# A change to a kernel

A Trainium2 kernel in raw Bass. Each change is traced through the code before it is run; then its result is given, and at the end why.

## The inputs

From the reference program:

~~~python
D_MODEL = 1024
BATCH = 1
SEQ = 256
DEPTH = 1
MIX = D_MODEL // 2
GM_CHUNK = 128
GM_GROUPS = 4
GM_GW = MIX // GM_GROUPS
CONV_WIDTH = 4
LRU_BLOCKS = 8
LRU_BW = MIX // LRU_BLOCKS
LRU_C = 8.0
N_HEADS = 8
HEAD_DIM = MIX // N_HEADS
N_KV = 2
HPG = N_HEADS // N_KV
CMP_LEN = 32
CMP_STRIDE = 16
SLC_LEN = 64
SLC_TOPN = 8
WIN = 512
Q_BLOCK = 128
NSA_Q = N_HEADS * HEAD_DIM
NSA_KV = N_KV * HEAD_DIM
POOL_WINDOWS = (2, 4, 8, 16)
POOL_GROUPS = len(POOL_WINDOWS)
POOL_GW = MIX // POOL_GROUPS
N_BRANCH = 4
N_GROUPS = 4
EXPERTS_PER_GROUP = 4
N_EXPERTS = N_GROUPS * EXPERTS_PER_GROUP
EXPERT_TOPK = 2
D_EXPERT = D_MODEL // 2
EPS = 1e-6
NEG_INF = -1e30
FORCE_SCORE = 1e6
IN_SPLITS = (MIX, MIX, MIX, MIX, NSA_Q, 6 * NSA_KV, 3 * N_HEADS, MIX, N_BRANCH * D_MODEL)
N_IN = sum(IN_SPLITS)
_gather_bg = jax.vmap(jax.vmap(_gather_blocks))
DEPTH_2 = 2
CHUNK = 64
HEAD_DIM_2 = 64
NORM_EPS = 1e-6
D_RWKV = D_MODEL // 2
N_RWKV_HEADS = D_RWKV // HEAD_DIM_2
D_CONV = D_MODEL // 2
def setup_inputs(seed=0):
    out = dict(first_inputs(seed))
    for name, value in second_inputs(seed + 1).items():
        if name != "x":
            out[name + "_2"] = value
    return out
def setup_inputs(seed=0):
    import zlib
    import numpy as np
    out = dict(_drawn_inputs(seed))
    spreads = {}
    factors = {'gm_norm_g': 8.0,
     'gm_b': 2.703,
     'lru_ba': 8.0,
     'lru_bx': 8.0,
     'cmp_pe': 8.0,
     'pool_scale': 2.914,
     'router_b_expert': 4.842,
     'a_lnx_g_2': 4.844,
     'a_lnx_b_2': 3.607,
     'b_ln_g_2': 3.477,
     'b_ln_b_2': 3.665,
     'c_q_norm_g_2': 7.591,
     'c_k_norm_g_2': 8.0,
     'router_b_group': 8.0}
    for name, (base, spread) in spreads.items():
        noise = np.random.default_rng([zlib.crc32(name.encode()), seed]).standard_normal(out[name].shape)
        drawn = base * np.exp(spread * noise) if base else spread * noise
        out[name] = jnp.asarray(drawn.astype(out[name].dtype))
    for name, factor in factors.items():
        out[name] = (out[name] * factor).astype(out[name].dtype)
    return out
~~~

## The kernel

This version passes the check below. Parts that the changes do not touch are left out, as marked.

~~~python
import numpy as np
import concourse.bass as bass
from concourse import mybir
from contextlib import ExitStack
FP32 = mybir.dt.float32
BF16 = mybir.dt.bfloat16
F32R = mybir.dt.float32r
ACT = mybir.ActivationFunctionType
ALU = mybir.AluOpType
AX = mybir.AxisListType
P = 128
D = 1024
T = 256
KD = D // P
MIX = 512
MT = MIX // P
TT = T // P
UNIT = 2048
UC = UNIT // KD
# ... lines 20 to 37 left out
ARENA = 26368
SIDES_2 = ["gu0", "gu1", "kk0", "kk1", "bo0", "bo1", "conv", "ln1", "ln2"] + ["f"] + [f"hs{n}" for n in range(8)]
SCALE = HD ** -0.5
N_GRP = 4
GRP_STEPS = N_EXP // N_GRP * D_EXP // UC
MOE_STEPS = N_GRP * GRP_STEPS
N_TILES = N_GRP + 1
SPARSE_STEPS = N_TILES * GRP_STEPS
N_SLOT = N_TILES * P
# ... lines 47 to 107 left out
BRANCH = 8
SQUARE = 4
# ... lines 110 to 120 left out
    both = np.stack([g, u], 4).transpose(3, 0, 2, 1, 4, 5).reshape(-1, 2, P, UNIT)
# ... lines 122 to 129 left out
    both = np.stack([g, u], 4).transpose(3, 0, 2, 1, 4, 5).reshape(-1, 2, P, UNIT)
# ... lines 131 to 147 left out
def lay_out(a):
# ... lines 149 to 162 left out
    ab = column_units(a["a_w_in_2"][0])
# ... lines 164 to 203 left out
def build(nc, x, gains, stream, small_1, cmp_w1, small_2, consts, slots, out):
    extra = 3 * (SPARSE_STEPS - MOE_STEPS)
    n_units = stream.shape[0] + extra
    with ExitStack() as ctx:
        def sb(name, shape, dt=FP32):
            return ctx.enter_context(nc.sbuf_tensor(name, shape, dt))
        sems = {}
        def S(name):
            if name not in sems:
                sems[name] = ctx.enter_context(nc.semaphore("s_" + name))
            return sems[name]
        ring = sb("ring", [P, RING, UNIT])
        con = sb("con", [P, W_C])
        with nc.sbuf_tensor("late_1", [P, DEAD_1], F32R) as late_1:
            pass
        sm1 = sb("sm1", [P, W_1])
# ... lines 220 to 229 stand in the diff
        tiny = sb("tiny", [P, 256])
        overflow = sb("overflow", [P, 1], mybir.dt.int32)
        with nc.sbuf_tensor("arena", [P, ARENA], FP32) as arena:
# ... lines 233 to 238 stand in the diff
        with nc.sbuf_tensor("hid_m", [P, 2, 2, 2, P], F32R) as hid_m, nc.sbuf_tensor("place_m", [P, N_GRP, T], F32R) as place_m:
            pass
        hid_2 = sb("hid_2", [P, 2, 2, 2, T], F32R)
        with nc.sbuf_tensor("y_2", [P, 2, D], F32R) as y_2:
            pass
        F = sb("F", [P, TT, D])
        with nc.sbuf_tensor("junk", [P, TT, 2 * D], BF16) as junk:
            pass
        with nc.sbuf_tensor("ST", [P, TT, N_SLOT], F32R) as ST, nc.sbuf_tensor("sil_m", [P, UC], FP32) as sil_m, \
                nc.sbuf_tensor("mid_m", [P, 2, UC], FP32) as mid_m:
            pass
# ... lines 250 to 252 left out
        h_hi, h_lo = h_2[:, 0, :, :], h_2[:, 1, :, :]
        bank = [ctx.enter_context(nc.psum_tensor(f"bank{n}", [P, 512], FP32)) for n in range(8)]
        sums = bank[0:4]
        def C(name):
            a, w = OFF_C[name]
            return con[:, a:a + w]
        def P1(name):
            a, w = OFF_1[name]
            return sm1[:, a:a + w]
# ... lines 262 to 264 left out
        def tiles(ap, n):
            return ap.rearrange("p (m t) -> p m t", m=n)
# ... lines 267 to 301 left out
        v1 = tiles(cut(TT * MIX), TT)
        gates3 = tiles(cut(TT * 24), TT)
        KPE = 2 * 16 + 4
        att_sp = cut(2 * 16 * KPE + 2 * T)
        att_s = tiles(att_sp[:, 0:768], 2)
        att_p = [att_sp[:, 768:1152], att_sp[:, 1152:1536], kvc_flat[:, 0:384]]
# ... lines 308 to 316 stand in the diff
        g_exp, key, one_g, in_g, o1, o2, rest, tmp_8 = (tiles(cut(8), 2) for _ in range(8))
        before = cut(12)
        picked = cut(32).rearrange("p (t g e) -> p t g e", t=2, g=4)
        w_6 = tiles(cut(12), 2)
        over_4, over_1 = cut(4), cut(1)
        def place_of(i):
            return place_m[:, i, :] if i < N_GRP else late_1[:, 4 * MIX:4 * MIX + T]
# ... lines 324 to 360 left out
        hb_a, hb_x, lam_t, lam_z, lam_l, lam_c = (small(20 + 4 * n, 4) for n in range(6))
# ... lines 362 to 368 left out
        ss_p, ss_n, rp, rn, ss_t = small(200, 4), small(204, 2), small(206, 2), small(208, 2), small(210, 2)
        rc, qg8, minus_half = small(212, 6 * N_TILES), small(104, 1), small(244, 1)
# ... lines 371 to 389 left out
        D_UNITS = {"proj": 0, "branch": PROJ_1, "w_out": PROJ_1 + BRANCH, "moe": PROJ_1 + BRANCH + SQUARE}
# ... lines 391 to 438 left out
        FOLLOW = {"moe": "ffn0", "ffn1": "ffn2"}
        def in_order(name, n):
            if n < 3 * STEPS[name]:
                return name, n
            return (FOLLOW[name], n - 3 * STEPS[name]) if name in FOLLOW else None
        TURN0, HI0, H32, n_turn, n_hi, n_32 = {}, {}, {}, 0, 0, 0
# ... lines 445 to 451 stand in the diff
        SUMS = {"moe": ("w_out", "add"), "ffn0": ("moe", "first"), "ab": ("ffn0", "half"), "ffn1": ("ab_out", "whole"),
                "ffn2": ("ffn1", "half"), "c": ("ffn2", "half"), "ffn3": ("c_out", "whole"), "end": ("ffn3", "half")}
        SIDE_BEFORE = {"moe": "po1", "ffn1": "ln2", "c": "ln2", "ffn3": "hs7"}
        BY_TILE = ("ab", "c")
        def turn_bank(name, t, half):
            return (4, 7)[half] if name in BY_TILE else 4 + 2 * t + half
        FIRST_SPLIT = {"moe": "moe", "ffn1": "ffn1", "c": "c", "ffn3": "ffn3"}
        SPLIT_EARLY = {"moe": 2, "ffn1": 2, "c": 1, "ffn3": 2}
        POSTS = [name for name in NORMS if name in SUMS and SUMS[name][1] in ("half", "whole")]
        SCALED = ("proj", "ab", "c")
        WITH_H = ("proj", "c")
        GAIN_POST = {name: len(NORMS) - 1 + n for n, name in enumerate(["ffn0"] + POSTS)}
        def sums_ready(name, t):
            of = SUMS[name][0]
            if name == "ffn0":
                return "scattered", 2 * (N_TILES - 1) + t + 1
            if t == 0:
                return "sums_0", NB[name] - (NB[name] > NB["ffn0"])
            return "unit_used", D_UNITS[of] + (3 * STEPS[of] if of in STEPS else SQUARE)
        def schedule(run_slot, run_mg):
# ... lines 472 to 474 left out
                    if j >= 3:
                        run_slot(2 * (j - 3) + half)
# ... lines 477 to 484 stand in the diff
        block = ctx.enter_context(nc.Block())
        @block.sync
        def _(sp):
            group = []
            def unit_at(u):
                m0 = D_UNITS["moe"]
# ... lines 491 to 495 left out
                if not group:
                    sp.wait_ge(S("route_dve"), AT["over_ok"])
# ... lines 498 to 505 left out
            def load_gain(row, place):
                sp.dma_start(G[:, place, :], gains[row:row + 1, :].to_broadcast([P, D])).then_inc(S(f"gain{place}"), 16)
# ... lines 508 to 513 left out
            sp.dma_start(sm1[:, :], small_1[:, :]).then_inc(S("sm1"), 16)
# ... lines 515 to 522 left out
            for u in range(RING, n_units):
                if u in gain_at:
                    name = gain_at[u]
                    if name != "end":
                        sp.wait_ge(S("hs"), 2 * NB[name])
                        load_gain(NB[name], 1)
                    if name != "moe":
                        sp.wait_ge(S("x_new"), 2 * (NB[name] - 1))
# ... lines 531 to 534 left out
            for t in range(TT):
                sp.wait_ge(S("x_new"), 2 * (NB["end"] - 1) + t + 1)
# ... lines 537 to 539 left out
        def _(pool):
# ... lines 541 to 560 left out
            def pre_power(name, t):
                pool.wait_ge(S("ss_n"), 2 * NB[name] + t + 1)
                power(rn[:, t:t + 1], ss_n[:, t:t + 1], EPS).then_inc(S("rn"), 1)
# ... lines 564 to 567 left out
            pool.wait_ge(S("x_turned"), 4)
            link(pool.memset(att_sp[:, 0:32 * KPE], 0.0))
            pool.memset(rec[:, :, 0:3], 0.0).then_inc(S("zeroed"), 1)
            pool.wait_ge(S("unit_used"), PROJ_SPLIT)
# ... lines 572 to 593 left out
            pool.wait_ge(S("x_turned"), 4 * NB["ab"] + 4)
# ... lines 595 to 601 left out
        def _(act):
# ... lines 603 to 620 left out
            def split(name, n):
                unit = D_UNITS[name] + n
                act.wait_ge(S(f"unit{unit % RING}"), 16 * (unit // RING + 1))
                if PREV[unit] is not None:
                    act.wait_ge(S("unit_used"), PREV[unit] + 1)
                act.activation(w_slot(unit)[:, 0, :], ring[:, unit % RING, :], ACT.Copy).then_inc(S("w_hi"), 1)
# ... lines 627 to 629 left out
            def post_sums(name):
                kind, of = SUMS[name][1], FIRST_SPLIT.get(name)
                for t in range(TT):
# ... lines 633 to 642 left out
                    elif kind == "first":
                        act.wait_ge(S("x_moe"), t + 1)
                        act.activation(junk[:, t, 0:D], X[:, t, :], ACT.Square, scale=1.0 / 32,
# ... lines 646 to 652 stand in the diff
                        turned_in(name, t)
                        pre_sums(name, t)
                    if of and t == 0 and SPLIT_EARLY[name] < 2:
                        split(of, 1)
            def pre_sums(name, t):
                if name == "proj":
                    act.wait_ge(S(("x", "x2")[t]), 16)
                else:
                    act.wait_ge(S("x_new"), 2 * (NB[name] - 1) + t + 1)
                act.activation(SQ[:, 4 * t:4 * t + 4, :] if name == "proj" else tiles(junk[:, t, D:2 * D], 4),
                               tiles(X[:, t, :], 4), ACT.Square, scale=1.0 / 32,
                               accum_out=ss_n[:, t:t + 1]).then_inc(S("ss_n"), 1)
            def turned_in(name, t):
                tok = slice(t * P, (t + 1) * P)
                for half in range(2):
                    ks, src = slice(4 * half, 4 * half + 4), tiles(bank[turn_bank(name, t, half)][:, :], 4)
                    act.wait_ge(S("x_turned"), 4 * NB[name] + 2 * t + half + 1)
                    if name == "ab":
                        act.activation(H[:, ks, tok], src, ACT.Copy).then_inc(S("h_32"), 1)
                    else:
                        act.activation(h_hi[:, ks, tok], src, ACT.Copy).then_inc(S("h_hi"), 1)
# ... lines 674 to 704 left out
            act.activation(v_rstd, v_ss, ACT.Sqrt, bias=C("eps")[:, 0:1], scale=1.0 / MIX).then_inc(S("v_sums"), 1)
# ... lines 706 to 718 left out
            def weights_out(n):
# ... lines 720 to 723 left out
                act.activation(att_t[:, n % 2, 0:w], bank[2 + n % 2][:, 0:w], ACT.Copy).then_inc(S("pt_free"), 1)
            def run_mg(j, half):
# ... lines 726 to 733 left out
                if j == 2:
                    act.wait_ge(S("lam_dve"), AT["lam_abs"])
                    act.activation(lam_z, lam_t, ACT.Exp, scale=-1.0).then_inc(S("lam_act"), 1)
                    act.wait_ge(S("lam_dve"), AT["lam_u"])
                    act.activation(lam_l, lam_t, ACT.Ln).then_inc(S("lam_act"), 1)
# ... lines 739 to 755 left out
                if j == 13:
                    act.wait_ge(S("lam_dve"), AT["log_a"])
                    act.activation(th_i[:, :, :], th_r[:, :, :], ACT.Tanh).then_inc(S("tanh_l"), 1)
                    act.activation(th_r[:, :, :], th_r[:, :, :], ACT.Exp).then_inc(S("decay"), 1)
                if j == 15:
                    act.wait_ge(S("lam_dve"), AT["e_ok"])
                    act.activation(e_b[:, :, :], e_b[:, :, :], ACT.Sqrt).then_inc(S("e_root"), 1)
            def run_slot(n):
                if n < N_SLOTS:
                    exp(n)
                if 2 <= n < N_SLOTS + 2:
# ... lines 767 to 773 stand in the diff
                def split_at(n):
# ... lines 775 to 803 stand in the diff
                        act.wait_ge(S("route_dve"), AT["rc_ok"])
                    act.wait_ge(S("unit_used"), m0 + place_A("moe", s) + 2)
                    act.activation(sil_m[:, :], bank[4][:, 0:UC], ACT.Silu, scale=rc[:, 6 * i + 4:6 * i + 5]).then_inc(S("m_silu"), 1)
# ... lines 807 to 809 left out
                    act.activation(hid_m[:, s % 2, :, 0, :], tiles(bank[5][:, 0:T], 2), ACT.Copy).then_inc(S("m_hi"), 1)
                    if s == 2:
                        act.wait_ge(S("route_pe"), AT["placed"])
                        act.activation(place_m[:, 0:2, :], tiles(bank[0][:, :], 2), ACT.Copy)
                        act.activation(place_m[:, 2:4, :], tiles(bank[1][:, :], 2), ACT.Copy)
                        act.activation(place_of(N_GRP), bank[2][:, 0:T], ACT.Copy).then_inc(S("route_act"), 1)
# ... lines 816 to 824 left out
            def gated(name):
# ... lines 826 to 830 left out
                def silu(s, t):
                    if s == 0:
                        act.wait_ge(S("rn"), 2 * NB[name] + t + 1)
                    if t == 0:
                        act.wait_ge(S("gu_0"), GU0[name] + s + 1)
                    else:
                        act.wait_ge(S("unit_used"), D_UNITS[name] + place_A(name, s) + 2)
                    act.activation(sil[:, t, :], bank[4 + t][:, 0:UC], ACT.Silu, scale=rn[:, t:t + 1]).then_inc(S("silu"), 1)
                def hid_in(s, ts):
                    act.wait_ge(S("hid_turned"), TURN0[name] + s + ts.start + 1)
                    tok = slice(P * ts.start, P * ts.stop)
                    act.activation(hid_2[:, s % 2, :, 0, tok], tiles(bank[6][:, :], 2)[:, :, tok], ACT.Copy).then_inc(S("hid_hi"), 1)
# ... lines 843 to 883 left out
            for n in range(2):
                act.wait_ge(S("side_full"), SI[f"gu{n}"] + 1)
                act.activation(gup[:, 2 * n:2 * n + 2, :], tiles(bank[7][:, :], 2), ACT.Copy).then_inc(S("side_free"), 1)
# ... lines 887 to 901 left out
            act.activation(bh_tok, bank[3][:, :], ACT.Copy, scale=-1.0).then_inc(S("tok_ok"), 1)
# ... lines 903 to 921 left out
            for c in range(TT):
                act.wait_ge(S("rw_full"), 3 * c + 1)
                act.activation(rw_r, bank[4 * c][:, :], ACT.Copy).then_inc(S("rw_r"), 1)
                make_diags(DIAG_RUNS[3 * c])
                act.wait_ge(S("rw_full"), 3 * c + 2)
                act.activation(rw_u, bank[4 * c + 1][:, :], ACT.Copy).then_inc(S("rw_u"), 1)
# ... lines 928 to 932 left out
            act.activation(gn_rs, gn_sum, ACT.Sqrt, bias=C("eps")[:, 1:2], scale=1.0 / HD).then_inc(S("gn_root"), 1)
# ... lines 934 to 939 left out
            act.activation(e_mean, bank[7][:, 0:T], ACT.Copy, scale=1.0 / MIX).then_inc(S("side_free"), 1)
# ... lines 941 to 955 left out
            for n in range(4):
                split_ahead("c", n, C_SPLIT)
                evac(f"c{8 + n}", f_v[:, :, n * UC:(n + 1) * UC], ACT.Copy, scale=0.5)
                if n == 2:
                    act.wait_ge(S("f_dve"), AT["f_abs"])
                    act.activation(fe[f_rows, :], fa[f_rows, :], ACT.Exp, scale=-1.0).then_inc(S("f_act"), 1)
                if n == 3:
                    act.wait_ge(S("f_dve"), AT["f_one"])
                    act.activation(fl[f_rows, :], fa[f_rows, :], ACT.Ln).then_inc(S("f_act"), 1)
            def turned_out(n):
                act.wait_ge(S("side_full"), SI[f"hs{n}"] + 1)
# ... lines 967 to 1009 left out
        def _(dve):
# ... lines 1011 to 1049 left out
            def gained(name, t):
                if t == 0:
                    dve.wait_ge(S("gain1"), 16 * (NB[name] + 1))
                if t == 0 and name == "ffn0":
                    dve.wait_ge(S("scattered"), 2 * N_TILES)
                if name in SCALED:
                    dve.wait_ge(S("rn"), 2 * NB[name] + t + 1)
                    ins = dve.scalar_tensor_tensor(F[:, t, :], X[:, t, :], rn[:, t:t + 1], G[:, 1, :], ALU.mult, ALU.mult)
                else:
                    ins = dve.tensor_tensor(F[:, t, :], X[:, t, :], G[:, 1, :], ALU.mult)
                ins.then_inc(S("hs"), 1)
            def turned_in(name, t):
                tok = slice(t * P, (t + 1) * P)
                for half in range(2):
# ... lines 1064 to 1066 left out
                    dve.wait_ge(S("h_hi"), HI0[name] + 2 * t + half + 1)
                    dve.tensor_tensor(h_lo[:, ks, tok], src, h_hi[:, ks, tok].bitcast(FP32), ALU.subtract).then_inc(S("h_lo"), 1)
# ... lines 1069 to 1079 left out
            dve.wait_ge(S("sm1"), 16)
# ... lines 1081 to 1085 left out
            dve.tensor_tensor(lam_t, lam_d, P1("lam"), ALU.max).then_inc(S("lam_dve"), 1)
# ... lines 1087 to 1178 left out
            def lam_1():
                dve.wait_ge(S("lam_act"), AT["lam_z"])
                dve.tensor_scalar(lam_t, lam_z, 1.0, None, ALU.add).then_inc(S("lam_dve"), 1)
            def lam_2():
                dve.wait_ge(S("lam_act"), AT["lam_l"])
# ... lines 1184 to 1241 left out
            for n in range(4):
                if n == 3:
                    link(dve.tensor_scalar(SQ[:, :, :], SQ[:, :, :], 0.5, None, ALU.mult))
                for half in range(2):
                    unit = 2 * n + half
                    dve.wait_ge(S("unit_used"), D_UNITS["branch"] + unit + 1)
                    for b in range(2):
# ... lines 1249 to 1254 left out
                            dve.wait_ge(S("br_free"), 2 * unit + b + 1)
                            dve.scalar_tensor_tensor(SQ[:, d0:d0 + 2, :], H[:, d0:d0 + 2, :], 0.5, SQ[:, d0:d0 + 2, :],
                                                     ALU.mult, ALU.add).then_inc(S("merged"), 1)
# ... lines 1258 to 1278 stand in the diff
            def const_4(name):
                return C(name).unsqueeze(1).to_broadcast([P, 2, N_GRP])
            def first_top(dst, src, top):
# ... lines 1282 to 1284 left out
                return dve.tensor_tensor(dst, key, bc(k_max, 4), ALU.is_equal)
            def sparse():
                m0, places = D_UNITS["moe"], 3 * SPARSE_STEPS
# ... lines 1288 to 1301 stand in the diff
                        dve.wait_ge(S("y_hi"), 2 * i + half + 1)
                        dve.tensor_tensor(y_2[:, 1, d], bank[6 + half][:, :], y_2[:, 0, d].bitcast(FP32), ALU.subtract)\
                           .then_inc(S("y_lo"), 1)
                def add_back(i, t):
                    dve.wait_ge(S("scattered"), 2 * i + t + 1)
# ... lines 1307 to 1319 stand in the diff
                link(dve.tensor_reduce(g_max, gl, AX.X, ALU.max))
                first_top(one_g, gl, g_max).then_inc(S("route_dve"), 1)
                dve.tensor_tensor(g_exp, gl, bc(g_max, 4), ALU.subtract).then_inc(S("route_dve"), 1)
                dve.wait_ge(S("route_dve"), AT["one_g"])
                link(dve.tensor_tensor(tmp_8, one_g, const_4("grp_at"), ALU.mult))
                link(dve.tensor_reduce(g_ofs, tmp_8, AX.X, ALU.add))
                for t in range(TT):
                    ins = dve.tensor_tensor(picked[:, t, :, :], lg[:, t, 4:20].rearrange("p (g e) -> p g e", g=4),
                                            one_g[:, t, :].unsqueeze(2).to_broadcast([P, 4, 4]), ALU.mult)
# ... lines 1329 to 1332 left out
                dve.wait_ge(S("route_pe"), AT["ranked"])
                dve.tensor_copy(before, bank[5][:, 0:12]).then_inc(S("route_dve"), 1)
                dve.wait_ge(S("route_dve"), AT["rank_read"])
# ... lines 1336 to 1347 left out
                dve.tensor_tensor(w2, m2, m1, ALU.subtract).then_inc(S("route_dve"), 1)
# ... lines 1349 to 1351 left out
                dve.wait_ge(S("route_act"), AT["rt_e"] + 1)
# ... lines 1353 to 1356 left out
                link(dve.tensor_tensor(w1, w1, rn, ALU.mult))
# ... lines 1358 to 1360 left out
                dve.tensor_tensor(w_6[:, :, 0:4], o1, o2, ALU.add)
                dve.tensor_copy(w_6[:, :, 4:6], bc(rn, 2)).then_inc(S("route_dve"), 1)
                link(dve.tensor_scalar(over_4, before[:, 8:12], float(P), None, ALU.is_gt))
# ... lines 1364 to 1373 stand in the diff
                    dve.wait_ge(S("m_silu"), s + 1)
                    e = 6 * i + j // 2
                    dve.scalar_tensor_tensor(mid_m[:, s % 2, :], bank[4][:, UC:2 * UC], rc[:, e:e + 1], sil_m[:, :], ALU.mult, ALU.mult)\
# ... lines 1377 to 1380 left out
                    dve.tensor_tensor(hid_m[:, s % 2, :, 1, :], tiles(bank[5][:, 0:T], 2), hid_m[:, s % 2, :, 0, :].bitcast(FP32),
                                      ALU.subtract).then_inc(S("m_lo"), 1)
# ... lines 1383 to 1393 left out
            def gated(name):
# ... lines 1395 to 1403 left out
                def hid_left(s, ts):
# ... lines 1405 to 1407 left out
                    dve.tensor_tensor(hid_2[:, s % 2, :, 1, tok], tiles(bank[6][:, :], 2)[:, :, tok],
                                      hid_2[:, s % 2, :, 0, tok].bitcast(FP32), ALU.subtract).then_inc(S("hid_done"), 1)
# ... lines 1410 to 1434 left out
            def shift(n):
                dve.wait_ge(S("proj_free"), GI[f"ab{n}"] + 1)
# ... lines 1437 to 1455 left out
            dve.tensor_tensor(e_p[:, :, :], cum_l[:, :, :], lw[:, :, :], ALU.subtract).then_inc(S("logs"), 1)
# ... lines 1457 to 1518 left out
            for c in range(TT):
                for p in range(4):
                    for par in range(2):
                        job = 8 * c + 2 * p + par
                        dve.wait_ge(S("gram_full"), job + 1)
                        dve.tensor_tensor(gram[:, 8 * c + 4 * par + p, :, :], tiles(bank[par + 2 * (p % 2)][:, :], 4),
                                          tiles(C("gram"), 4), ALU.mult).then_inc(S("gram_free"), 1)
# ... lines 1526 to 1603 left out
            def scaled_out(n):
# ... lines 1605 to 1607 left out
                if n >= 2:
                    dve.wait_ge(S("side_full"), SI[f"hs{n - 2}"] + 1)
# ... lines 1610 to 1620 left out
            def forget_2():
                dve.wait_ge(S("f_act"), AT["f_exp"])
                dve.tensor_scalar(fa[s, :], fe[s, :], 1.0, None, ALU.add).then_inc(S("f_dve"), 1)
            def forget_3():
                dve.wait_ge(S("f_dve"), AT["f_one"])
# ... lines 1626 to 1629 left out
                dve.wait_ge(S("f_act"), AT["f_log"])
# ... lines 1631 to 1648 left out
            def fox_slot(n):
                if n < N_FOX:
# ... lines 1651 to 1654 left out
                    dve.tensor_tensor(fat_s[:, b, :], bank[b][:, 0:384], C("mask3"), ALU.add).then_inc(S("fsc_free"), 1)
# ... lines 1656 to 1684 left out
        def _(pe):
# ... lines 1686 to 1699 left out
            def x_turn(name, t):
                pe.wait_ge(S("hs"), 2 * NB[name] + t + 1)
                for half in range(2):
# ... lines 1703 to 1708 left out
                    ins.then_inc(S("x_turned"), 1)
# ... lines 1710 to 1714 left out
            def split_channels(ps, name, n):
# ... lines 1716 to 1718 left out
                ins.then_inc(S("unit_used"), 1)
            def split_tokens(ps, name, n, ts=range(TT)):
# ... lines 1721 to 1726 left out
                if t == TT - 1:
                    ins.then_inc(S("unit_used"), 1)
# ... lines 1729 to 1743 left out
            def unit_channels(ps, w, halves=(0, 1)):
                for c in halves:
                    ins = project(ps[:, c * T:(c + 1) * T], lambda k: w[:, k, c * P:(c + 1) * P])
                if c == 1:
                    ins.then_inc(S("unit_used"), 1)
            def half_unit(name, half):
                n = FULL[name][1] - 1
                if half == 0:
                    unit_channels(group_begin(name), unit_ready(n), (0,))
                else:
# ... lines 1754 to 1760 stand in the diff
            keep_busy(16)
            pe.wait_ge(S("h_lo"), 4)
            for name in ("u0", "u1", "v0", "v1", "ga0", "ga1", "re0", "re1", "q0", "q1", "kvc"):
                (split_tokens if name[0] == "v" else split_channels)(group_begin(name), "proj", FULL[name][1] - 1)
            pe.wait_ge(S("con"), 16)
            for c, kind in enumerate("sw"):
                n = FULL[f"v{kind}"][1] - 1
                ps, w = group_begin(f"k{kind}"), split_ready("proj", n)
                halves(ps[:, 0:T], lambda a, k: w[a][:, k, 0:P], h_hi, h_lo, KD).then_inc(S("part_full"), 1)
                ps, w = group_begin(f"v{kind}"), unit_ready(n)
                pe.wait_ge(S("h_32"), 4)
                project_tokens(ps, lambda k: w[:, k, P:2 * P], P).then_inc(S("unit_used"), 1)
# ... lines 1773 to 1779 left out
            pe.wait_ge(S("sm1"), 16)
# ... lines 1781 to 1898 left out
            for n, y in ((0, u), (1, gate), (2, yc), (3, yd)):
                pe.wait_ge(S(ready[n][0]), ready[n][1])
                for half in range(2):
# ... lines 1902 to 1911 left out
                    ins.then_inc(S("unit_used"), 1)
            def square(name, src, then):
                def part(t, n):
                    tok, half = slice(t * P, (t + 1) * P), (n % 2) * UC
                    w = unit_ready(D_UNITS[name] + n)
# ... lines 1917 to 1920 left out
                for n in range(SQUARE):
                    ins = part(0, n)
                ins.then_inc(S("sums_0"), 1)
                for n in range(SQUARE):
                    part(1, n).then_inc(S("unit_used"), 1)
                    if n == 1:
# ... lines 1927 to 1949 stand in the diff
                pe.matmul(bank[5][:, 0:4], earlier, one_g[:, 0, :], start=True, stop=True)
                pe.matmul(bank[5][:, 4:8], earlier, one_g[:, 1, :], start=True, stop=False)
                pe.matmul(bank[5][:, 4:8], ones, one_g[:, 0, :], start=False, stop=True)
                pe.matmul(bank[5][:, 8:12], ones, one_g[:, 0, :], start=True, stop=False)
                pe.matmul(bank[5][:, 8:12], ones, one_g[:, 1, :], start=False, stop=True).then_inc(S("route_pe"), 1)
                def gather(i, n):
                    at = 2 * P * (i // 2) if i < N_GRP else N_SLOT - 2 * P
                    for k in range(2):
                        d = slice((2 * n + k) * P, (2 * n + k + 1) * P)
                        for t in range(TT):
                            if i == 0 and n == 0 and k == 0:
                                pe.wait_ge(S("slots_ok"), t + 1)
                                pe.wait_ge(S("f_lo"), t + 1)
# ... lines 1963 to 1966 left out
                def gate_up(s, half):
# ... lines 1968 to 1976 left out
                    ins.then_inc(S("unit_used"), 1)
                def down(s):
# ... lines 1979 to 1989 left out
                    ins.then_inc(S("unit_used"), 1)
                def turn(s):
# ... lines 1992 to 1994 left out
                    for f in range(2):
                        ins = pe.transpose(bank[5][:, f * P:(f + 1) * P], mid_m[:, s % 2, f * P:(f + 1) * P], C("ident"))
                    ins.then_inc(S("m_turned"), 1)
                def scatter(i):
                    pe.wait_ge(S("y_lo"), 2 * i + 2)
                    if i == 0:
# ... lines 2001 to 2007 stand in the diff
                                ins = pe.matmul(sums[2 * t + half][:, :], place_of(i)[:, t * P:(t + 1) * P],
                                                y_2[:, a, 512 * half:512 * half + 512], start=(a == 0), stop=(a == 1))
                        ins.then_inc(S("scattered"), 1)
                keep_busy(6)
                for n in range(4):
                    gather(0, n)
                pe.wait_ge(S("gat_lo"), 4)
                for s in range(SPARSE_STEPS):
# ... lines 2016 to 2023 stand in the diff
                        for n in range(N_TILES):
                            for t in range(TT):
                                ins = pe.matmul(bank[7][:, 6 * n:6 * n + 6], ST[:, t, n * P:(n + 1) * P].bitcast(FP32), w_6[:, t, :],
                                                start=(t == 0), stop=(t == TT - 1))
                        ins.then_inc(S("route_pe"), 1)
                    gate_up(s, 1)
                    if s == 1:
                        pe.wait_ge(S("route_dve"), AT["rc_ok"])
                    if j == 1 and i:
                        pe.wait_ge(S("y_lo"), 2 * i)
                    if s:
# ... lines 2035 to 2040 stand in the diff
                                                   ST[:, t, n * P:(n + 1) * P].bitcast(FP32), C("ident"))
                        ins.then_inc(S("route_pe"), 1)
# ... lines 2043 to 2049 left out
                scatter(N_TILES - 1)
                x_turn("ffn0", 0)
            def gated(name, then):
                u0, g0, last = D_UNITS[name], GU0[name], STEPS[name] - 1
                turns = [TURN0[name]]
                def gate_up(s, t):
# ... lines 2056 to 2058 left out
                    for j in range(2):
# ... lines 2060 to 2062 left out
                        if s == 0:
                            pe.wait_ge(S("h_lo"), HI0[name] + 2 * t + j + 1)
                        for k in range(4):
                            x_hi, x_lo = (x[:, 4 * j + k, t * P:(t + 1) * P] for x in (h_hi, h_lo))
                            first, end = j == 0 and k == 0, j == 1 and k == 3
# ... lines 2068 to 2070 left out
                        if t == 1:
                            ins.then_inc(S("unit_used"), 1)
# ... lines 2073 to 2102 left out
                for s in range(1, last + 1):
# ... lines 2104 to 2106 left out
                    if s < last:
                        down_ready(s - 1, range(0, 2))
                        down_tile(s - 1, 0)
                        down_tile(s - 1, 1).then_inc(S("unit_used"), 1)
# ... lines 2111 to 2116 left out
                down_tile(last - 1, 1).then_inc(S("unit_used"), 1)
                down_ready(last, range(1, 2))
                down_tile(last, 1).then_inc(S("unit_used"), 1)
# ... lines 2120 to 2133 left out
            pe.wait_ge(S("h_32"), H32["ab"] + 2)
# ... lines 2135 to 2138 left out
            pe.wait_ge(S("h_32"), H32["ab"] + 4)
            for n in (6, 0):
                ab_unit_tile(n, 1).then_inc(S("unit_used"), 1)
# ... lines 2142 to 2161 left out
            def head_sums(name, src, ready, count):
                ps = side_begin(name)
                pe.wait_ge(S(ready), count)
                pe.matmul(ps[:, :], C("head1"), src, start=True, stop=True).then_inc(S("side_full"), 1)
# ... lines 2166 to 2342 left out
            def gate_quarter(j):
# ... lines 2344 to 2346 left out
                for n in range(12 * late, 12 * late + 12):
                    wp, x = ((0, h_hi), (1, h_hi), (0, h_lo))[n // KD]
# ... lines 2349 to 2412 left out
~~~

## The check

Each version is built for the chip and then run in the instruction-level simulator with its race detector on. The run must end, and the outputs must be finite and agree with the reference within bounds. A version can fail by a data race, a semaphore race, a deadlock, NaN or inf, wrong values, a read of memory that it has not written, or a refusal by the build. The simulator fills memory that was never written with NaN and refuses most reads of bytes that still belong to an earlier tile. The race detector takes semaphore waits and drains, with what follows from them, as order. Queue order serves between TensorE's matmuls and transposes, except in the row-tile case below; on another engine it does not order a compute instruction's write after an earlier compute instruction's read, whatever the distance. It also counts as data races, when nothing orders them, two engines on one PSUM bank and 32-partition quadrant, reads included; two matmuls from different row tiles of one tiling mode into one bank and quadrant; and two Pool instructions in which different Q7 cores both read or both write the same 16 partitions, the cores being counted from each operand's start partition. A wait on an engine's compute instruction covers its earlier compute instructions. Most reads of SBUF or PSUM bytes last written under another tensor's name are refused, padding included.

## Change 1, to the kernel above

~~~diff
--- before.py
+++ after.py
@@ -220,10 +220,10 @@
         sm2 = sb("sm2", [P, W_2])
         X = sb("X", [P, TT, D])
         G = sb("G", [P, 2, D])
-        with nc.sbuf_tensor("f_lo", [P, TT, D], F32R) as f_lo:
+        with nc.sbuf_tensor("f_hi", [P, TT, D], F32R) as f_hi:
             pass
         H = sb("H", [P, KD, T])
-        with nc.sbuf_tensor("f_hi", [P, TT, D], F32R) as f_hi:
+        with nc.sbuf_tensor("f_lo", [P, TT, D], F32R) as f_lo:
             pass
         SQ = sb("SQ", [P, KD, T])
         rstd = sb("rstd", [P, T])
@@ -233,6 +233,8 @@
             pass
         w_a = sb("w_a", [P, SPLIT, 2, UNIT], F32R)
         with nc.sbuf_tensor("xg", [P, 2, 2, KD, P], F32R) as xg:
+            pass
+        with nc.sbuf_tensor("h_route", [P, KD, T], FP32) as h_route:
             pass
         h_2 = sb("h_2", [P, 2, KD, T], F32R)
         w_b = sb("w_b", [P, SLOTS - SPLIT, 2, UNIT], F32R)
@@ -308,9 +310,7 @@
         keys_2 = tiles(att_sp[:, 32 * KPE:32 * KPE + 2 * T], 2)
         kpe = att_sp[:, 0:32 * KPE].rearrange("p (c l n) -> p c l n", c=2, l=16)
         v_junk = SQ[:, 4:8, :].rearrange("p k t -> p (k t)")
-        w_r2 = late_1[:, 0:2 * KD * 20].rearrange("p (a k n) -> p a k n", a=2, k=KD)
         slot_no = sm1[:, MIX:MIX + N_SLOT]
-        lg_t = sm1[:, 3 * MIX:3 * MIX + T]
         cut = Carve(sm1, 4 * MIX, 3 * MIX + T)
         lg = tiles(cut(40), 2)
         g_max, k_max, rank, slot, g_ofs, m1, m2, w1, w2, g_sum = (cut(2) for _ in range(10))
@@ -445,7 +445,7 @@
         for name in ("proj", "moe", "ffn0", "ab", "ffn1", "ffn2", "c", "ffn3"):
             TURN0[name], HI0[name], H32[name] = n_turn, n_hi, n_32
             n_turn += STEPS.get(name, -1) + 1 if name != "moe" else 0
-            n_hi += 0 if name == "ab" else 4
+            n_hi += 0 if name in ("ab", "moe") else 4
             n_32 += 4 if name in ("proj", "ab", "c") else 0
         NORMS = ["proj", "moe", "ffn0", "ab", "ffn1", "ffn2", "c", "ffn3", "end"]
         NB = {name: n for n, name in enumerate(NORMS)}
@@ -477,8 +477,8 @@
             for n in range(26, N_SLOTS + 3):
                 run_slot(n)
         AT = {}
-        for steps in (("one_g", "rt_1", "rank_read", "rt_2", "w_6", "over_ok", "rc_ok"), ("lg_full", "lg_turned", "ranked", "rc_full", "placed"),
-                      ("lg_t", "rt_e", "rt_e", "place_ok"), ("lam_abs", "lam_u", "log_a", "e_ok"), ("lam_z", "lam_l"),
+        for steps in (("one_g", "rt_1", "rank_read", "rt_2", "w_6", "over_ok", "rc_ok"), ("lg_0", "lg_1", "ranked", "rc_full", "placed"),
+                      ("rt_e", "rt_e", "place_ok"), ("lam_abs", "lam_u", "log_a", "e_ok"), ("lam_z", "lam_l"),
                       ("f_abs", "f_one"), ("f_exp", "f_log")):
             for n, step in enumerate(steps):
                 AT.setdefault(step, n + 1)
@@ -646,7 +646,14 @@
                                        accum_out=ss_p[:, 2 * t:2 * t + 1]).then_inc(S("ss_f"), 1)
                     if name == "end":
                         continue
-                    if name in SCALED:
+                    if name == "moe":
+                        pre_sums(name, t)
+                        act.wait_ge(S("hs"), 2 * NB["moe"] + t + 1)
+                        act.activation(f_hi[:, t, :], F[:, t, :], ACT.Copy).then_inc(S("f_hi"), 1)
+                        act.wait_ge(S("x_turned"), 4 * NB["moe"] + 2 * t + 1)
+                        act.activation(h_route[:, 0:4, t * P:(t + 1) * P], tiles(bank[turn_bank("moe", t, 0)][:, :], 4), ACT.Copy)\
+                           .then_inc(S("x_route"), 1)
+                    elif name in SCALED:
                         pre_sums(name, t)
                         turned_in(name, t)
                     else:
@@ -767,7 +774,6 @@
                     weights_out(n - 2)
             schedule(run_slot, run_mg)
             act.wait_ge(S("merged"), 4)
-            act.activation(w_r2[:, 0, :, :], P1("w_route").rearrange("p (k n) -> p k n", k=KD), ACT.Copy).then_inc(S("wr_hi"), 1)
             post_sums("moe")
             def sparse():
                 m0, places = D_UNITS["moe"], 3 * SPARSE_STEPS
@@ -775,29 +781,23 @@
                     split(*(("moe", n) if n < places else ("ffn0", n - places)))
                 def gather_hi(i, n):
                     act.wait_ge(S("gathered"), 4 * max(i - 1, 0) + n + 1)
-                    src = bank[n][:, :].rearrange("p (k b c) -> p k b c", k=2, b=2)
-                    bufs = range(2) if i == 0 else (i % 2,)
-                    for b in bufs:
-                        half = b if i == 0 else int(i > 2)
-                        ins = act.activation(xg[:, b, 0, 2 * n:2 * n + 2, :], src[:, :, half, :], ACT.Copy)
-                    ins.then_inc(S("gat_hi"), 1)
+                    src = bank[n][:, :].rearrange("p (k b c) -> p k b c", k=2, b=2)[:, :, int(i in (1, 3, 4)), :]
+                    act.activation(xg[:, i % 2, 0, 2 * n:2 * n + 2, :], src, ACT.Copy).then_inc(S("gat_hi"), 1)
                 def y_high(i):
                     act.wait_ge(S("unit_used"), m0 + place_D("moe", GRP_STEPS * (i + 1) - 1) + 1)
                     for half in range(2):
                         act.activation(y_2[:, 0, 512 * half:512 * half + 512], bank[6 + half][:, :], ACT.Copy).then_inc(S("y_hi"), 1)
-                act.wait_ge(S("unit_used"), D_UNITS["w_out"] + SQUARE)
-                for t in range(TT):
-                    act.activation(f_hi[:, t, :], F[:, t, :], ACT.Copy).then_inc(S("f_hi"), 1)
-                act.wait_ge(S("route_pe"), AT["lg_full"])
-                act.activation(lg_t[0:20, :], bank[7][0:20, 0:T], ACT.Copy).then_inc(S("route_act"), 1)
                 split_at(2)
                 act.wait_ge(S("route_dve"), AT["rt_1"])
                 act.activation(g_exp, g_exp, ACT.Exp).then_inc(S("route_act"), 1)
                 act.wait_ge(S("route_dve"), AT["rt_2"])
                 act.activation(w2, w2, ACT.Exp).then_inc(S("route_act"), 1)
+                act.activation(sil_m[:, 0:1], C("ones")[:, 0:1], ACT.Silu)
                 for n in range(4):
                     gather_hi(0, n)
                 split_at(3)
+                for n in range(4):
+                    gather_hi(1, n)
                 for s in range(SPARSE_STEPS):
                     i, j = s // GRP_STEPS, s % GRP_STEPS
                     if s == 0:
@@ -1258,21 +1258,34 @@
                         elif n:
                             dve.wait_ge(S("br_free"), 2 * unit + b + 1)
                             link(dve.tensor_tensor(SQ[:, d0:d0 + 2, :], SQ[:, d0:d0 + 2, :], H[:, d0:d0 + 2, :], ALU.add))
+            def route_in(t):
+                if t == 1:
+                    low_tokens(0)
+                dve.wait_ge(S("x_turned"), 4 * NB["moe"] + 2 * t + 2)
+                dve.tensor_copy(h_route[:, 4:8, t * P:(t + 1) * P], tiles(bank[turn_bank("moe", t, 1)][:, :], 4))\
+                   .then_inc(S("x_route_2"), 1)
+                if t == 1:
+                    low_tokens(1)
+            def low_tokens(t):
+                if t == 0:
+                    dve.wait_ge(S("unit_used"), D_UNITS["w_out"] + SQUARE)
+                dve.wait_ge(S("f_hi"), t + 1)
+                dve.tensor_tensor(f_lo[:, t, :], F[:, t, :], f_hi[:, t, :].bitcast(FP32), ALU.subtract).then_inc(S("f_lo"), 1)
             def norms(name):
                 of = FIRST_SPLIT.get(name)
                 for t in range(TT):
                     if of and t < SPLIT_EARLY[name]:
                         split(of, t)
                     sums_in(name, t)
-                    if name != "end":
+                    if name == "moe":
+                        gained(name, t)
+                        route_in(t)
+                    elif name != "end":
                         gained(name, t)
                         turned_in(name, t)
                     if of and t == 0 and SPLIT_EARLY[name] < 2:
                         split(of, 1)
             dve.wait_ge(S("merged"), 4)
-            dve.wait_ge(S("wr_hi"), 1)
-            dve.tensor_tensor(w_r2[:, 1, :, :], P1("w_route").rearrange("p (k n) -> p k n", k=KD),
-                              w_r2[:, 0, :, :].bitcast(FP32), ALU.subtract).then_inc(S("wr_lo"), 1)
             norms("moe")
             def bc(x, n):
                 return x.unsqueeze(2).to_broadcast([P, 2, n])
@@ -1288,14 +1301,10 @@
                 def split_at(n):
                     split(*(("moe", n) if n < places else ("ffn0", n - places)))
                 def gather_lo(i, n):
-                    dve.wait_ge(S("gat_hi"), 4 * max(i - 1, 0) + n + 1)
-                    src = bank[n][:, :].rearrange("p (k b c) -> p k b c", k=2, b=2)
-                    bufs = range(2) if i == 0 else (i % 2,)
-                    for b in bufs:
-                        half = b if i == 0 else int(i > 2)
-                        ins = dve.tensor_tensor(xg[:, b, 1, 2 * n:2 * n + 2, :], src[:, :, half, :],
-                                                xg[:, b, 0, 2 * n:2 * n + 2, :].bitcast(FP32), ALU.subtract)
-                    ins.then_inc(S("gat_lo"), 1)
+                    dve.wait_ge(S("gat_hi"), 4 * i + n + 1)
+                    src = bank[n][:, :].rearrange("p (k b c) -> p k b c", k=2, b=2)[:, :, int(i in (1, 3, 4)), :]
+                    dve.tensor_tensor(xg[:, i % 2, 1, 2 * n:2 * n + 2, :], src, xg[:, i % 2, 0, 2 * n:2 * n + 2, :].bitcast(FP32),
+                                      ALU.subtract).then_inc(S("gat_lo"), 1)
                 def y_low(i):
                     for half in range(2):
                         d = slice(512 * half, 512 * half + 512)
@@ -1307,13 +1316,10 @@
                     for half in range(2):
                         d = slice(512 * half, 512 * half + 512)
                         dve.tensor_tensor(X[:, t, d], sums[2 * t + half][:, :], X[:, t, d], ALU.add).then_inc(S("x_part"), 1)
-                for t in range(TT):
-                    dve.wait_ge(S("f_hi"), t + 1)
-                    dve.tensor_tensor(f_lo[:, t, :], F[:, t, :], f_hi[:, t, :].bitcast(FP32), ALU.subtract).then_inc(S("f_lo"), 1)
-                dve.wait_ge(S("route_pe"), AT["lg_turned"])
                 dve.wait_ge(S("rn"), 2 * NB["moe"] + 2)
                 for t in range(TT):
-                    ins = dve.scalar_tensor_tensor(lg[:, t, :], bank[6][:, 20 * t:20 * t + 20], rn[:, t:t + 1], P1("b_route"),
+                    dve.wait_ge(S("route_pe"), AT[f"lg_{t}"])
+                    ins = dve.scalar_tensor_tensor(lg[:, t, :], bank[2 * t][:, 0:20], rn[:, t:t + 1], P1("b_route"),
                                                    ALU.mult, ALU.add)
                 link(ins)
                 gl = lg[:, :, 0:4]
@@ -1364,10 +1370,12 @@
                 link(dve.tensor_tensor(over_4, over_4, C("grp_no"), ALU.mult))
                 link(dve.tensor_reduce(over_1, over_4, AX.X, ALU.add))
                 dve.tensor_copy(overflow[:, :], over_1).then_inc(S("route_dve"), 1)
+                for n in range(4):
+                    gather_lo(1, n)
+                dve.wait_ge(S("route_pe"), AT["rc_full"])
+                dve.tensor_copy(rc, bank[7][:, 0:6 * N_TILES]).then_inc(S("route_dve"), 1)
                 split_at(2)
                 split_at(3)
-                dve.wait_ge(S("route_pe"), AT["rc_full"])
-                dve.tensor_copy(rc, bank[7][:, 0:6 * N_TILES]).then_inc(S("route_dve"), 1)
                 dve.wait_ge(S("route_dve"), AT["rc_ok"])
                 for s in range(SPARSE_STEPS):
                     i, j = s // GRP_STEPS, s % GRP_STEPS
@@ -1754,7 +1762,7 @@
                     unit_channels(bank[5 + GI[name] % 2], ring[:, n % RING, :].rearrange("p (k n) -> p k n", k=KD), (1,))
             def keep_busy(count):
                 for _ in range(count):
-                    pe.matmul(bank[0][:, 0:P], C("ident"), C("ident"), start=True, stop=True)
+                    pe.matmul(bank[1][:, 0:P], C("ident"), C("ident"), start=True, stop=True)
             pe.wait_ge(S("con_id"), 16)
             for t in range(TT):
                 x_turn("proj", t)
@@ -1927,23 +1935,21 @@
                         x_turn(then, 0)
             pe.wait_ge(S("merged"), 4)
             square("w_out", SQ, "moe")
-            keep_busy(6)
+            route_w = P1("w_route").rearrange("p (k n) -> p k n", k=KD)
+            def logits(t):
+                pe.wait_ge(S("x_route"), t + 1)
+                pe.wait_ge(S("x_route_2"), t + 1)
+                for k in range(KD):
+                    ins = pe.matmul(bank[2 * t][:, 0:20], h_route[:, k, t * P:(t + 1) * P], route_w[:, k, :],
+                                    start=(k == 0), stop=(k == KD - 1))
+                ins.then_inc(S("route_pe"), 1)
+            logits(0)
+            keep_busy(2)
             x_turn("moe", 1)
+            keep_busy(2)
+            logits(1)
             def sparse():
                 m0 = D_UNITS["moe"]
-                keep_busy(3)
-                pe.wait_ge(S("h_lo"), HI0["moe"] + 4)
-                pe.wait_ge(S("wr_lo"), 1)
-                for a, (wp, x) in enumerate(((0, h_hi), (1, h_hi), (0, h_lo))):
-                    for k in range(KD):
-                        ins = pe.matmul(bank[7][0:20, 0:T], w_r2[:, wp, k, :], x[:, k, :], start=(a == 0 and k == 0),
-                                        stop=(a == 2 and k == KD - 1))
-                ins.then_inc(S("route_pe"), 1)
-                keep_busy(3)
-                pe.wait_ge(S("route_act"), AT["lg_t"])
-                for t in range(TT):
-                    ins = pe.transpose(bank[6][:, 20 * t:20 * t + 20], lg_t[0:20, t * P:(t + 1) * P], C("ident")[0:20, 0:20])
-                ins.then_inc(S("route_pe"), 1)
                 keep_busy(8)
                 pe.wait_ge(S("route_dve"), AT["one_g"])
                 earlier, ones = C("gram")[:, 0:P], C("ones")
@@ -2001,7 +2007,7 @@
                         pe.wait_ge(S("route_act"), AT["place_ok"])
                     if i:
                         pe.wait_ge(S("x_part"), 4 * i)
-                        pe.wait_ge(S("gat_lo"), 4 * min(i + 1, N_TILES - 1))
+                        pe.wait_ge(S("gat_lo"), 4 * min(i + 2, N_TILES))
                     for t in range(TT):
                         for half in range(2):
                             for a in range(2):
@@ -2016,8 +2022,8 @@
                     i, j = s // GRP_STEPS, s % GRP_STEPS
                     if s:
                         pe.wait_ge(S("m_ok"), s)
-                    if j == 0 and i >= 2:
-                        pe.wait_ge(S("gat_lo"), 4 * i)
+                    if j == 0 and i:
+                        pe.wait_ge(S("gat_lo"), 4 * (i + 1))
                     gate_up(s, 0)
                     if s == 0:
                         pe.wait_ge(S("route_dve"), AT["w_6"])
@@ -2035,6 +2041,7 @@
                         down(s - 1)
                     turn(s)
                     if s == 1:
+                        pe.wait_ge(S("gat_lo"), 8)
                         for n in range(N_TILES):
                             for t in range(TT):
                                 ins = pe.transpose(bank[n // 2][:, (n % 2) * T + t * P:(n % 2) * T + (t + 1) * P],
~~~

### Trace

1. Hunks in order.
 - Allocation: `f_hi` now lies over `H` and `f_lo` over `SQ` (2048 fp32 each). `h_route` [P,8,256] FP32 joins `xg` at the start of `h_2`.
 - `w_r2` and `lg_t` go.
 - `n_hi` skips "moe". The `AT` names become `lg_0`, `lg_1`, and `lg_t` leaves the ACT list.
 - ACT `post_sums("moe")` writes `f_hi` and `h_route[:, 0:4]`, with semaphore `x_route`. The `wr_hi` copy goes.
 - ACT `sparse`: one `xg` buffer per `gather_hi`, a one-column Silu into `sil_m`, and `gather_hi(1, n)`.
 - DVE: `route_in`, `low_tokens`, `gather_lo(1, n)`, logits read from banks 0 and 2, and the `rc` copy placed before the splits.
 - PE: `keep_busy` on bank 1, `logits(t)` into bank 2t, and new `gat_lo` thresholds.

2. `f_hi` over `H`: is `H` still being read? DVE's last reads of it are the `merged` instructions at n = 3, with four increments. ACT runs `act.wait_ge(S("merged"), 4)` before `post_sums("moe")`. PE's branch work was waited for by DVE through `unit_used` before those merges. No reader remains.

3. `f_lo` over `SQ`: `square("w_out", SQ, "moe")` reads `SQ` as PE operand until its last `part(1, 3)`. `low_tokens(0)` waits `unit_used >= D_UNITS["w_out"] + SQUARE`, which is the increment of that last part. `low_tokens(1)` follows on DVE. Could this wait deadlock? It sits in `route_in(1)`. PE after part(1,1) runs `x_turn("moe", 0)`, which needs only `hs` = 3 from `gained("moe", 0)`, then parts 2 and 3. `gained(0)` precedes the wait in DVE's queue, so PE reaches the increment.

4. Same-engine reads on DVE: `low_tokens(t)` reads `F[:, t]`, which DVE wrote in `gained`. The Trainium skill, on VectorE's DRAIN, says queue order does not make such a read safe. `low_tokens(0)` comes after `route_in(0)`'s wait for `x_turned` 4+2 = 6, and `low_tokens(1)` after `x_turned` 8. PE issued those only after `hs` 3 and 4, so the writes are complete.

5. `h_route` lies over `h_hi`, last used in the projection. ACT waits `x_turned` 4+2t+1 and DVE waits 4+2t+2. PE's projection matmuls precede these turns and PE completes matmuls in order. Writes are split: ACT takes k 0..3 from banks 4 (t=0) and 6 (t=1), DVE takes k 4..7 from banks 5 and 7. Two engines never share a bank here. All 8 k are written under the name `h_route` before `logits(t)` passes `x_route >= t+1` and `x_route_2 >= t+1`.

6. `logits(t)` overwrites `sums[2t]`. For t=0, bank 0 held w_out sums, read by DVE in `sums_in` before `hs` = 3. PE's wait on `x_route_2` = 1 covers it. For t=1, `x_route_2` = 2 covers bank 2. Operand shapes: lhsT [128,128], rhs [128,20], output [128,20], all fp32. `start=(k == 0)` and `stop=(k == 7)` form one group per bank. `keep_busy(2)` hits bank 1, whose sums were read in the same `sums_in(0)`, so bank 0's logits survive. `keep_busy(8)` also uses bank 1 while DVE may read banks 0 and 2. The 16 at the start precede the other PE work. `keep_busy(6)` precedes `gather(0, n)` on PE, where bank 1 holds nothing awaited. Any call in omitted lines cannot be judged.

7. `route_w` is `P1("w_route")`, now read later than before. PE waits `sm1` 16. Printed writers of the dead part of sm1 are `slot_no` (512..1151), the carve from 1792, and `late_1` 2048..2303. `OFF_1` is not printed. `P1("b_route")` is read by DVE at the same stage. The place tile is written only after `placed`. Removing `w_r2` removes a write at 0..319. Nothing printed touches `w_route`.

8. DVE logits: route_pe 1 and 2 match `lg_0`, `lg_1`; ranked 3, rc_full 4, placed 5 match PE's remaining increments. Is bank 2 written while bank 0 is read? They are different banks. `rn` is waited to 2·1+2 = 4. ACT list: exp 1, exp 2, place_ok 3, which matches three increments, and `AT["rt_e"] + 1` is 2.

9. `HI0`: proj 0, moe 4, ffn0 4. "moe" no longer increments `h_hi` or `h_lo`, so ffn0's first wait for `h_lo` is 5, which is its own first increment. `x_turned` still advances by four for "moe".

10. `gat_hi`/`gat_lo` counts. PE gathers pairs: `gathered` 4 for tiles 0 and 1, then 8, 12, 16 by `max(i - 1, 0)`. `gather_hi(1, n)` waits n+1 and takes half 1. Tile 2 takes half 0, tile 3 half 1, and tile 4 half 1 of the pair at slot 384. `gat_hi` after tile i is 4(i+1), and DVE waits 4i+n+1. Before tile 1's gate_up PE waits `gat_lo` 8, and for tile 4 it waits 20. `scatter(1)` waits 12, `scatter(3)` 20, `scatter(4)` 20. Each shows the next tile left banks 0..3.

11. `scatter(0)` has no `gat_lo` wait. At s = 1 the transposes write banks 0..2 after `pe.wait_ge(S("gat_lo"), 8)`, so tile 1's evacuation of all four banks is over, and the scatter comes later on PE.

12. `xg[:, 0]` lies on the 8 KiB of `h_route`. `gather_hi(0, n)` waits `gathered`, a PE increment later than both `logits`, so their reads are complete. `xg[:, 1]` is first written by gather 1 and read by PE only after `gat_lo` 8. `gather_lo(0, n)` must be in omitted lines.

13. Deadlock check: PE at s=0 does `gate_up(0, 0)`, then waits `w_6` and gives `rc_full`. DVE gives `w_6` and `over_ok`, then `gather_lo(1)`, needing ACT `split_at(3)` and `gather_hi(1)`. `split_at(3)` needs a unit load, and `gather_hi(1, n)` needs `gathered`. DVE then waits `rc_full`, for which `gate_up(0, 0)` needs the early split. PE's wait for `rc_ok` and `gat_lo` 8 at s=1 comes after `rc_full`. `split_at(2)` and `(3)` on DVE follow `rc_full`, while `gate_up(1, 0)` and `gate_up(1, 1)` come later on PE. No cycle appears.

14. The dummy Silu writes `sil_m[:, 0:1]` from SBUF, over bytes of `junk[:, 1, 512:]`. ACT wrote `junk` itself. The preceding wait on `rt_2` depends on `rn` and hence on ACT's sums. The later real `sil_m` write follows `gathered`/`gat_lo` traffic. Input `ones` is loaded constant data, and the output is legal.

15. Values: an fp32 product replaces a three-term split, so routing is no coarser. Space does not grow, because `h_route` fits under `h_2`'s 16 KiB.

16. Weighing: no printed line yields a fault. The riskiest new access is `f_lo` over `SQ`, closed by the wait on `D_UNITS["w_out"] + SQUARE`. Next come the logits in banks 0 and 2, closed by `x_route_2`. The remaining doubt rests on hidden `keep_busy` calls and the place of `w_route`. The forecast is a pass.

Verdict before the run: it passes the check (chance of passing: 82 in 100).

### Result

The version failed with a data race.

~~~text
PsumBankConflict: PSUM bank conflict (core 0): Activation READ(bank0) and the earlier DVE READ(bank0) both use PSUM bank 0, partitions 0-31, and nothing orders them: the earlier instruction is DVE instruction #364 and engine Activation is only synchronized with DVE instructions through #359.
Prior Instruction I-3999 : DVE TensorTensor wait:S[s_gat_hi]>=1 out=[dt.float32r@xg_set+1024:[[4096, 128], [1, 256]]] in=[dt.float32@bank0_set:[[512, 128], [256, 2], [1, 128]], dt.float32@xg_set:[[4096, 128], [1, 256]]] op=AluOpType.subtract  update:S[s_gat_lo]++1
Current Instruction I-1477 : ACT Activation wait:S[s_gathered]>=1 out=[dt.float32r@xg_set+2048:[[4096, 128], [1, 256]]] in=[dt.float32@bank0_set+128:[[512, 128], [256, 2], [1, 128]], 0, 1, 0] func=ActivationFunctionType.Copy  update:S[s_gat_hi]++1
~~~

## Trying a fix

The earlier access, DVE #364, is `gather_lo(0, 0)`: it waits `gat_hi` 1 and reads both k blocks of bank 0 from offset 0. The ACT read is `gather_hi(1, 0)`: offset 128, half 1, output `xg` + 2048. It waits only `gathered` 1, because `4 * max(i - 1, 0) + n + 1` gives tiles 0 and 1 the same threshold. ACT order puts it after `gather_hi(0, n)`, which releases DVE but does not wait for it. Splitting the two-tile evacuation into a second ACT pass, `gather_hi(1, n)`, set this off in all four banks. ACT must see `gather_lo(0, n)` finish: `gat_lo` n + 1. Put inside `gather_hi`, the wait covers each bank. Tiles 2 to 4 wait on new PE gathers, likely ordered by the PE's `gat_lo` waits.

~~~diff
--- before.py
+++ after.py
@@ -782,4 +782,6 @@
                 def gather_hi(i, n):
                     act.wait_ge(S("gathered"), 4 * max(i - 1, 0) + n + 1)
+                    if i == 1:
+                        act.wait_ge(S("gat_lo"), n + 1)
                     src = bank[n][:, :].rearrange("p (k b c) -> p k b c", k=2, b=2)[:, :, int(i in (1, 3, 4)), :]
                     act.activation(xg[:, i % 2, 0, 2 * n:2 * n + 2, :], src, ACT.Copy).then_inc(S("gat_hi"), 1)
~~~

`gat_lo` reaches n + 1 only when DVE has finished its tile 0 read of bank n, so the two reads of each bank are ordered. No count or space changes. The new wait could only deadlock if `gather_lo(0, n)` needed something after ACT's `gather_hi(1, n)`; it needs `gat_hi` n + 1, already given, and likely stands before `over_ok`. A later conflict hidden by this one, in the left-out loop lines, is the main risk. Chance of passing: 86 in 100.

The patched version passed the check.

The pass confirms that ordering ACT's tile 1 reads after DVE's tile 0 reads is enough for the check; the patched version was not run on a chip. The patch cures the fault and keeps the change. It gives up only the overlap of those two reads on each bank. The remarks on PE's gathers for tiles 2 to 4, and on `gather_lo(0, n)` before `over_ok`, rest on left-out lines and say "likely".

## Why change 1 failed

The check counts unordered accesses by two engines to one PSUM bank and quadrant as a race, reads included, so a wait showing only that PE has filled the bank does not separate its two readers.

Before the change, one ACT visit per bank copied both halves under `for b in bufs`. DVE followed it through `gat_hi`, and ACT did not return to the bank until PE had written it again, by the place transposes or a new gather.

On a chip, the Trainium skill's PSUM page gives ScalarE-read with VectorE-read collisions as `PSUM_COLLISION`, with mostly wrong data. Overlap would do harm; whether these two instructions overlap in time was not run.

The trace in hindsight. Step 10 has its counts right but is incomplete. It noted that `gathered` 4 serves "for tiles 0 and 1", yet never asked what keeps ACT's second read of a bank apart from DVE's first. For `i` = 2 the wait is 4+n+1, a new fill of the bank, which likely follows a PE wait for `gat_lo`; the gather call itself is left out. For `i` = 1 there is no new fill.

Step 11 looked at the PE side of these banks only, and step 13 listed `gather_hi(1)` just for deadlock. Step 5 separated the engines by bank for the turn banks, and steps 6 and 8 looked at the logit banks, but the readers of the gather banks were not paired.

Step 16's "no printed line yields a fault" is therefore false. The printed waits of `gather_hi` and `gather_lo` show the unordered pair, so the doubt did not rest only on hidden `keep_busy` calls and the place of `w_route`. The patched version adds the one wait on `gat_lo` that this pairing would have asked for.

Two smaller slips did not cause the failure. Step 6 says that the 16 `keep_busy` matmuls at the start precede the other PE work; the `x_turn("proj", t)` calls come before them, but their turn banks are 4 to 7. In step 10, `scatter(4)` has no next tile: its count of 20 is that of tile 4 itself.

To carry over. When two engines use the same PSUM bank and quadrant, list every access there and find an order, by a wait or a chain of waits, between each cross-engine pair, reads against reads included; a producer count that the first pass already met orders neither reader after the other.
